# A change to a kernel

A Trainium2 kernel in raw Bass. Each change is traced through the code before it is run; then its result is given, and at the end why.

## The inputs

From the reference program:

~~~python
D_MODEL = 1024
BATCH = 1
SEQ = 128
DEPTH = 2
DEC_BATCH = 1
DEC_SEQ = 256
PAST_LEN = 128
GRID_W = 64
N_HEADS = 4
DK = D_MODEL // 8
DV = D_MODEL // 4
DK_TOT = N_HEADS * DK
DV_TOT = N_HEADS * DV
GATE_RANK = 16
GATE_TAU = 16.0
CHUNK = 64
N_GLA = (DEPTH + 1) // 2
N_MLSTM = DEPTH // 2
GLA_IN = 2 * DK_TOT + 2 * DV_TOT + 2 * GATE_RANK
MLSTM_IN = 2 * DK_TOT + 2 * DV_TOT + 4 * N_HEADS
N_GROUPS = 4
EXPERTS_PER_GROUP = 8
N_EXPERTS = N_GROUPS * EXPERTS_PER_GROUP
D_EXPERT = D_MODEL // 4
TOP_K_IN_GROUP = 2
DN_ALPHA = (2.0 * DEPTH) ** 0.25
DN_BETA = (8.0 * DEPTH) ** -0.25
LN_EPS = 1e-5
kernel_name = "hybrid_gla_mlstm_hmoe_diffusion_step"
F32 = jnp.float32
~~~

The reference program's inputs, by name, type and shape:

~~~text
x_prompt: float32 [1, 128, 1024]
x_sample: float32 [1, 256, 1024]
state_gla_S: float32 [1, 1, 2, 4, 128, 256]
state_mlstm_C: float32 [1, 1, 2, 4, 128, 256]
state_mlstm_n: float32 [1, 1, 2, 4, 128]
state_mlstm_m: float32 [1, 1, 2, 4]
c: float32 [1, 1024]
c_ctx: float32 [1024]
gla_w_in: float32 [1, 1024, 3104]
gla_w_gate: float32 [1, 2, 16, 512]
gla_b_gate: float32 [1, 2, 512]
gla_norm_g: float32 [1, 1024]
gla_w_out: float32 [1, 1024, 1024]
mlstm_w_in: float32 [1, 1024, 3088]
mlstm_b_gates: float32 [1, 4, 4]
mlstm_norm_g: float32 [1, 1024]
mlstm_w_out: float32 [1, 1024, 1024]
adaln_w: float32 [2, 1024, 6144]
adaln_b: float32 [2, 6144]
ln_g: float32 [2, 2, 1024]
ln_b: float32 [2, 2, 1024]
moe_w_group: float32 [2, 1024, 4]
moe_b_group: float32 [2, 4]
moe_w_expert: float32 [2, 1024, 32]
moe_b_expert: float32 [2, 32]
moe_w_gate: float32 [2, 32, 1024, 256]
moe_w_up: float32 [2, 32, 1024, 256]
moe_w_down: float32 [2, 32, 256, 1024]
~~~

## The kernel

This version passes the check below. Parts that the changes do not touch are left out, as marked.

~~~python
from contextlib import ExitStack
import numpy as np
import concourse.bass as bass
from concourse import mybir
F32 = mybir.dt.float32
BF16 = mybir.dt.bfloat16
I32 = mybir.dt.int32
ALU = mybir.AluOpType
ACT = mybir.ActivationFunctionType
AX = mybir.AxisListType.X
P = 128
D = 1024
KD = D // P
DEPTH = 2
N_CTX, N_LAT = 128, 256
N = N_CTX + N_LAT
NT = N // P
GRID_W = 64
H = 4
DK, DV = 128, 256
MV = DV // P
RANK = 16
TAU = 16.0
CH = 64
NCH = N // CH
NGRP, EPG = 4, 8
NE = NGRP * EPG
DE = 256
FE = DE // P
EPS = 1e-5
ALPHA = (2.0 * DEPTH) ** 0.25
CAP = 64
NS = 2 * N
NSP = NS + CAP
MAXJ = N // CAP - 1
MAXL = (NS - 1) // CAP
SC = NS // P
G = 2
PIECE = 2048
NPAIR = NE // G
FAR = NE * CAP
BLOCKS = N // CAP
CT = 4
MODN = PIECE // CT
MROUNDS = 6 * D // PIECE
BIG = 3.0e38
LATER_W = DEPTH * KD * (NGRP + NE)
SMALL_W = 4 * DEPTH * KD + 2 * KD + 2 * KD + KD // 2 * (N_LAT // GRID_W + GRID_W) + KD * 2 * RANK + 2 * H + LATER_W
TINY_W = 2 + 4 + DEPTH * (NGRP + NE)
STREAMS = ((0, 0, N_CTX), (1, N_CTX, N))
G_OUT = 2
PIECES = [("mod", 0, i) for i in range(18)] + [("in", 0, 1, 0)]
PIECES += [("mod", 0, i) for i in range(18, 21)] + [("in", 0, 1, j) for j in (1, 2)]
PIECES += [("mod", 0, i) for i in range(21, 24)] + [("in", 0, 2, 0)]
PIECES += [("mod", 1, i) for i in range(4)] + [("in", 0, 2, j) for j in (1, 2)]
# ... lines 56 to 68 stand in the diff
LATE_MODS = range(18, 24)
FRONT_BANK, COLUMN_BANK, FIRST_BANK = 5, 6, (0, 1, 2)
# ... lines 71 to 78 stand in the diff
LAST_BANK = (2, 6, 7)
ADDED = (1, 2, 0)
OUT_FILL = {(1, 0): ((0, (0, 1)),), (1, 1): ((0, (2, 3)),), (1, 2): ((1, (0, 1)),), (2, 1): ((1, (2, 3)),), (3, 1): ((0, (4, 5)),)}
HALF = D // 2
ROW_GROUPS = ((0,), (1, 2), (3, 4, 5))
X_SLOT = (2, 1, 0)
SC_FIRST = -(-(N + CAP) // P)
EARLY_SUMS, HIDDEN_SUMS, VALUE_SUMS = ((1, 0), (1, 1), (2, 1)), ((2, 0),), ((0, 0), (0, 1))
N_STATES = (10, 4)
FILL = (((), (3,), (5,), (6, 7)), (2, 4))
CHAIN = {(1, 0): (2, 3, 4, 5), (1, 1): (5, 4, 3, 2), (0, 0): (0, 1), (0, 1): (1, 0)}
CHAIN_ML = {(1, 0): (1, 2), (1, 1): (2, 1), (0, 0): (0,), (0, 1): (0,)}
def states_before(l, h):
    return N_STATES[0] * H * l + N_STATES[l] * h
def order(x):
    return ADDED if x % 2 else tuple(range(NT))
def turn_of(x, t):
    return x * NT + order(x).index(t)
def chain_steps(l):
    chain, out = (CHAIN, CHAIN_ML)[l], []
    for s in range(4):
        for lat, d in chain:
            if s < len(chain[lat, d]):
                out.append((lat, d, s, chain[lat, d][s], (not lat) or s < len(chain[lat, d]) - 1))
    return out
def state_places(l):
    past, out = {}, []
    for lat, d, s, n, more in chain_steps(l):
        if more:
            key = (6 + (n % 2, d)[l], 0)
            out.append((key, past.get(key)))
            past[key] = len(out) - 1
    return out
def is_neg(v):
    return isinstance(v, int) and v < 0
def backbone_step(nc, A, O):
    ctx = ExitStack()
    with ctx:
        def sb(name, shape, dt=F32):
            return ctx.enter_context(nc.sbuf_tensor(name, shape, dt))
        def sem(name):
            return ctx.enter_context(nc.semaphore(name))
        bank = [ctx.enter_context(nc.psum_tensor(f"bank{i}", [P, 512], F32)) for i in range(8)]
        ring = sb("ring", [P, G, 3, PIECE])
        small = sb("small", [P, SMALL_W])
        tiny = sb("tiny", [H, TINY_W])
        small_at, tiny_at = [0], [0]
        def packed(tile, at, parts, *dims):
            size = int(np.prod(dims))
            v = tile[0:parts, at[0]:at[0] + size]
            at[0] += size
            if len(dims) == 2:
                v = v.rearrange("p (a b) -> p a b", a=dims[0])
            if len(dims) == 3:
# ... lines 133 to 309 left out
        xcol = sb("xcol", [MAXL, 3])
        xdiag = sb("xdiag", [MAXL, 3, MAXL])
        xlist = sb("xlist", [P, 2 * MAXL])
        xcount = sb("xcount", [1, 1])
        xlisti = sb("xlisti", [1, 2 * MAXL + 1], I32)
        S = {n: sem(n) for n in (
            "small_in", "c_in", "state_in", "consts", "sc_zero", "front_in", "mod_sb", "mod_cols", "mod_ready", "h_ready", "gate_ps", "gate_ev",
            "bias_in", "gate_st", "tokens_in", "rows_in", "z_acc", "ln_var", "ln_std", "ln_coef", "hat_a", "hat_d", "turn_a", "turn_d",
            "ht_a", "ht_d", "x_new", "y_a", "y_d",
            "pj_ready", "pj_free", "gate_sp", "gate_d", "e_ready",
            "scaled", "am_sum", "qe_ready", "ot_ready", "ot_sb", "kt_ready", "kt_sb", "sc_ready", "am_ready", "num_ready", "ds_ready",
            "state_ready", "hvar", "hstd", "hcoef", "hnorm", "og_ready", "rd_ready", "num_cp",
            "fin_state",
            "h_out", "tok_ps", "tok_sb", "rt_ready", "list_col", "list_row", "gexp_in", "gexp", "assign", "ranks", "slots", "second", "lists", "diag_ready", "xg_first", "xg_ready",
            "cw_ready", "cw_step", "comb_done", "acc_done", "xs_ready", "gu_ready", "sg_ready", "hid_ready", "ht_ready", "ht_sb", "ya_ready", "yb_ready", "ya_sb", "yb_sb", "y_cut", "y_rest", "gate_mix",
            "rows_ready", "rows_out", "weight_ready", "colps", "colsb", "y_out", "m_out",
            "dve_step", "act_step", "pool_step", "heads_done", "gate_weights", "ml_consts")}
        late_at = sem("late_at")
        first_at = [sem(f"first_at{j}") for j in range(2)]
        spread_in = [sem(f"spread_in{b}") for b in range(2)]
        rows_at = [sem(f"rows_at{b}") for b in range(SC)]
        x_in = [sem(f"x_in{y}") for y in range(2)]
        out_state = [sem(f"out_state{b}") for b in range(2)]
        last_down = [sem(f"last_down{u}") for u in range(G)]
        used = [sem(f"used{j}") for j in range(3)]
        landed = [[sem(f"landed{u}_{j}") for j in range(3)] for u in range(G)]
        X = [{n: sem(f"x{n}{l}") for n in ("l0", "l1", "l2", "xs", "u0", "gu", "sg", "hid", "ht", "hts", "yb", "yas", "ybs", "cw", "cb")} for l in range(DEPTH)]
        early_w = SMALL_W - LATER_W
        SMALL = [(small[:, 0:early_w], A["small"][:, 0:early_w]), (tiny[:, :], A["tiny"])]
        N_SMALL = 16 * len(SMALL)
        N_CONST, N_STREAMS = 21, 2
        PJ_HEAD = 2 + NT
        PJ_FRONT = [1, 1]
        N_PJ_L0 = PJ_FRONT[0] + H * (PJ_HEAD + MV) - MV + 2 * NT + 2 * SC + 4
        PJ_END, PJ_QK = [], []
        for l in range(DEPTH):
            n = l * N_PJ_L0 + PJ_FRONT[l]
            PJ_END.append([n + (h + 1) * PJ_HEAD + max(h - 1, 0) * MV for h in range(H)])
            PJ_QK.append([PJ_END[l][h] - PJ_HEAD + 2 for h in range(H)])
        row_store = nc.dram_tensor("row_store", [H, 2, 2, N], F32).ap()
        h_store = [nc.dram_tensor(f"h_store{l}", [N, D], F32).ap() for l in range(DEPTH)]
        gate_store = nc.dram_tensor("gate_store", [2 * DEPTH, 2, D], F32).ap()
        def den_at(t):
            return (t + 1) % NT
        block = ctx.enter_context(nc.Block())
        @block.sync
        def _(sp):
            sp.dma_start(cT[:, :, :], A["cT"]).then_inc(S["c_in"], 16)
            def load(what, src, width=PIECE):
                g, j = AT[what]
                if g >= G:
                    sp.wait_ge(used[j], g - G + 1)
                sp.dma_start(ring[:, g % G, j, 0:width], src).then_inc(landed[g % G][j], 16)
            def load_first(j):
# ... lines 364 to 371 stand in the diff
                    if (l, n) == (1, 8):
                        g, j = AT["in", 0, 3, 0]
                        sp.wait_ge(landed[g % G][j], 16 * (g // G + 1))
                    load(what, A["w_mod"][l * MROUNDS * KD + n])
                    if l == 0 and n in (0, 2):
                        y = n // 2
                        sp.dma_start(xT[:, 4 * y:4 * y + 4, :], A["xT"][:, 4 * y:4 * y + 4, :]).then_inc(x_in[y], 16)
                    if (l, n) == (0, 1):
                        load_first(0)
                    if (l, n) == (0, 9):
                        load_first(1)
                        load_first(2)
                    if (l, n) == (0, 17):
# ... lines 385 to 397 stand in the diff
                            load_late(i)
                        sp.wait_ge(S["heads_done"], 1)
                        for i in (19, 20):
                            load_late(i)
                    continue
                if n > 0 or what[3] > 0:
                    continue
                g0 = EXP_AT[l]
                if l == 0:
                    sp.wait_ge(S["heads_done"], 1)
                assert g0 % G == 0
                p0 = l * NE // G
# ... lines 410 to 423 stand in the diff
                    if not (isinstance(i, int) and i == 0):
                        sp.wait_ge(S["yb_ready"], i + p0)
                    for u in range(G):
# ... lines 427 to 433 stand in the diff
                    sp.wait_ge(half, NT * (2 * l + 1))
                sp.wait_ge(rows_at[SC - 1], 16 * (l + 1))
                for u in range(G):
                    sp.wait_ge(landed[u][0], 16 * (g0 // G + 1))
                    sp.dma_start(early_up[u], A["w_moe"][(l * NE + G + u) * 3]).then_inc(landed[u][0], 16)
                sp.wait_ge(S["heads_done"], l + 1)
                sp.wait_ge(landed[0][1], 16 * (g0 // G + 1))
                sp.dma_start(early_up[2], A["w_moe"][(l * NE + G) * 3 + 1]).then_inc(landed[0][1], 16)
                for u in range(G):
                    sp.wait_ge(used[0], g0 + G)
                    sp.wait_ge(landed[u][0], 16 * (g0 // G + 2))
                    bring(2, u, 0)
                sp.wait_ge(S["gu_ready"], 1 + p0)
                bring(1, 1, 1)
                sp.wait_ge(landed[0][1], 16 * (g0 // G + 2))
                bring(2, 0, 1)
                down_weights(1)
                sp.wait_ge(S["gu_ready"], 2 + p0)
                bring(2, 1, 1)
                if l == 0:
                    sp.dma_start(st0[:, :, :], A["st_ml"]).then_inc(S["state_in"], 16)
                with sp.Fori(3, NE // G) as i:
                    up_weights(i)
                    down_weights(i - 1)
                for u in range(G):
                    sp.wait_ge(used[0], g0 + NE - G + u + 1)
                    sp.dma_start(ring[:, u, 0, :], A["w_moe"][(l * NE + NE - G + u) * 3 + 2]).then_inc(last_down[u], 16)
                sp.wait_ge(S["lists"], l + 1)
                n_ext = sp.value_load(xlisti[0:1, 2 * MAXL:2 * MAXL + 1], min_val=0, max_val=MAXL)
                with sp.If(n_ext > 0):
                    with sp.Fori(0, n_ext) as i:
                        e = sp.value_load(xlisti[0:1, bass.ds(i, 1)], min_val=0, max_val=NE - 1)
                        for j, freed in enumerate(("u0", "gu", "yb")):
                            sp.wait_ge(X[l][freed], i + 1)
                            sp.dma_start(ring[:, 0, X_SLOT[j], :],
                                         A["w_moe"][bass.ds((e + l * NE) * 3 + j, 1)].rearrange("a p n -> p (a n)"))\
                              .then_inc(X[l][f"l{j}"], 16)
                sp.wait_ge(used[2], g0 + NE)
            for i, t in enumerate(order(3)):
                sp.wait_ge(S["y_d"], i + 1)
                sp.dma_start(O["y_hi"][:, t, :], xtok[:, t, HALF:D]).then_inc(S["y_out"], 16)
                sp.wait_ge(S["y_a"], i + 1)
                sp.dma_start(O["y_lo"][:, :, t * P:(t + 1) * P], hT[:, 0:KD // 2, t * P:(t + 1) * P]).then_inc(S["y_out"], 16)
            sp.wait_ge(S["y_out"], 16 * 2 * NT)
        @block.gpsimd
        def _(pool):
            steps = [0]
            def own(ins):
                steps[0] += 1
                ins.then_inc(S["pool_step"], 1)
                pool.wait_ge(S["pool_step"], steps[0])
            def bring_bias(l, r):
                pool.dma_start(biasrow, A["modbias"][l * MROUNDS + r]).then_inc(S["bias_in"], 16)
            def store_gate(l, y):
# ... lines 488 to 497 left out
            def affine(x):
                pool.wait_ge(S["rows_in"], 32 * (x + 1))
                for t in order(x):
# ... lines 501 to 504 left out
                    pool.sem_inc(S["x_new"], 1)
# ... lines 506 to 622 left out
        def _(pe):
# ... lines 624 to 632 left out
            def mm(out, lhsT, rhs, start, stop):
                ins = pe.matmul(out, lhsT, rhs, start=start, stop=stop, skip_group_check=True)
                if read_pieces and start and not stop:
                    ins.then_inc(used[read_pieces.pop()], 1)
                return ins
            n_ds = [0]
            def piece(*what):
                if what[0:3] == ("in", 0, 0):
                    pe.wait_ge(first_at[1], 2 * 16)
                    return first_in[what[3]]
                gg, j = AT[what]
                pe.wait_ge(landed[gg % G][j], 16 * (gg // G + 1))
                return ring[:, gg % G, j, :]
            def mod_piece(l, i):
# ... lines 647 to 652 left out
                for c in range(CT):
                    ins = pe.matmul(b[c * P // CT:(c + 1) * P // CT, :], scT[:, k, :], w[:, c, :],
                                    start=k == 0, stop=k == KD - 1, skip_group_check=True)
                    if c == 0 and read_pieces:
                        ins.then_inc(used[read_pieces.pop()], 1)
                if not late:
                    ins.then_inc(used[AT["mod", l, i][1]], 1)
            def front_mod(k):
                j = AT["mod", 0, k][1]
# ... lines 662 to 669 left out
                ins.then_inc(used[j], 1)
# ... lines 671 to 709 left out
            def project_half(l, h, i):
# ... lines 711 to 716 left out
                if n < 2:
# ... lines 718 to 720 left out
                    if i == 3:
                        read_pieces.append(AT["in", l, h, 0][1])
                else:
# ... lines 724 to 727 left out
                    if n == PJ_HEAD - 1 and (l, h) != (0, 0):
                        read_pieces.append(AT["in", l, h, 1 + i % 2][1])
# ... lines 730 to 764 left out
                        ins = mm(bank[5 + d][:, c], ec[:, d * H + h, c], ea[:, d * H + h, c], True, True)
                    ins.then_inc(S["sc_ready"], 1)
                turn_keys(1)
                if h == 0:
                    for i in range(15, 18):
                        mod_piece(0, i)
                project(0, h + 1, 0)
                mod_turn(*divmod(h + 1, MROUNDS))
                if h >= 1:
                    turn_out(0, h - 1)
                pe.wait_ge(S["pj_free"], PJ_END[0][h])
                pe.wait_ge(S["am_sum"], h + 1)
                if h == 0:
                    pe.wait_ge(S["mod_ready"], 2)
                for t in range(NT):
                    mm(bank[2 + t // 2][:, t % 2 * DV:(t % 2 + 1) * DV], am_sum[:, t * P:(t + 1) * P], vt[:, b, t, 0:DV], t % 2 == 0, False)
                pe.wait_ge(S["kt_sb"], 2 * h + 2)
                pe.wait_ge(S["state_in"], 16)
                def inter(d, n, src):
                    q = slice((n % 2) * CH, (n % 2 + 1) * CH)
                    t = n // 2
                    return mm(bank[2 + t // 2][q, t % 2 * DV:(t % 2 + 1) * DV], ed[:, d * H + h, n * CH:(n + 1) * CH], src[:, 0:DV], False, False)
                def fill(s):
                    for i in FILL[0][s]:
                        project_half(0, h + 1, i)
                    if s == 1 and h == 0:
                        for i in range(18, 21):
                            mod_piece(0, i)
                    if s == 1 and h in (1, 2):
                        later_mods(h, range(8 * h - 8, 8 * h - 4))
                if h == H - 1:
                    pe.wait_ge(S["pj_free"], n_pj[0])
                chain(h, inter, fill).then_inc(S["num_ready"], 1)
                project(0, h + 1, PJ_HEAD - 1)
                if h == 0:
                    for i in range(21, 24):
                        mod_piece(0, i)
                if h in (1, 2):
                    later_mods(h, range(8 * h - 4, 8 * h))
            def attend_mlstm(h):
                b = h % 2
                pe.wait_ge(S["state_ready"], states_before(1, h))
                pe.wait_ge(S["pj_free"], PJ_QK[1][h])
                if h >= 1:
                    pe.wait_ge(S["kt_sb"], 2 * H + h)
                    pe.wait_ge(S["am_ready"], 2 * H + 2 * h)
                for t in range(NT):
                    ins = pe.transpose(bank[7][:, t * P:(t + 1) * P], kT[:, b, t * P:(t + 1) * P], ident[:, :])
                ins.then_inc(S["kt_ready"], 1)
                for t in range(NT):
                    c = slice(t * P, (t + 1) * P)
                    ins = mm(bank[6][:, c], kT[:, b, c], qT[:, b, c], True, True)
                ins.then_inc(S["sc_ready"], 1)
                if h >= 1:
                    project(1, h + 1, 0)
                    turn_out(1, h - 1)
                    pe.wait_ge(S["num_cp"], h)
                if h == H - 1:
                    pe.wait_ge(S["pj_free"], n_pj[0])
                    out_products(1, 0, 0, range(4))
                pe.wait_ge(S["pj_free"], PJ_END[1][h])
                pe.wait_ge(S["kt_sb"], 2 * H + h + 1)
                pe.wait_ge(S["state_in"], 32)
                def den(d, rows, t, left, right):
                    n = DV + den_at(t)
                    return mm(bank[3 + 2 * d][rows, n:n + 1], left, right[:, DV:DV + 1], False, False)
                def main(d, rows, t, left, right, start):
                    if t == NT - 1:
                        return mm(bank[3 + 2 * d][rows, 0:DV + 1], left, right, start, False)
                    return mm(bank[2 + 2 * d][rows, t * DV:(t + 1) * DV], left, right[:, 0:DV], start and t == 0, False)
                for d in range(2):
                    pe.wait_ge(S["am_ready"], 2 * H + 2 * h + d + 1)
                    for t in (2, 0, 1):
                        main(d, slice(0, P), t, am[:, d, t * P:(t + 1) * P], vt[:, b, t, :], True)
                        if t < 2:
                            den(d, slice(0, P), t, am[:, d, t * P:(t + 1) * P], vt[:, b, t, :])
                places = state_places(1)
                base = states_before(1, h)
                def outer(lat):
                    for d in range(2):
                        n = CHAIN_ML[lat, d][0]
                        (bk, col), taken_by = places[n_ds[0] - base]
                        if taken_by is not None:
                            pe.wait_ge(S["state_ready"], base + taken_by + 1)
                        mm(bank[bk][:, col:col + DV + 1], ktok[:, d, n, :], vt[:, b, n, :], True, True).then_inc(S["ds_ready"], 1)
                        n_ds[0] += 1
                def inter(s):
                    for d in range(2):
                        t = CHAIN_ML[1, d][s]
                        if s == 1:
                            pe.wait_ge(S["state_ready"], base + d + 1)
                        src = st0[:, d * H + h, :] if s == 0 else st[:, 2 + d, 1, :]
                        left = qe[:, d, t * P:(t + 1) * P]
                        if t < NT - 1:
                            den(d, slice(0, P), t, left, src)
                        ins = main(d, slice(0, P), t, left, src, False)
# ... lines 861 to 866 stand in the diff
                for n in range(1, PJ_HEAD):
                    project(1, h + 1, n)
            def chain(h, inter, fill):
                b = h % 2
                places = state_places(0)
                base = states_before(0, h)
                made = {}
                steps = chain_steps(0)
                for s in range(4):
                    fill(s)
                    if h == H - 1:
                        for y, ks in OUT_FILL.get((s, 0), ()):
                            out_products(0, 0, y, ks)
                    for lat in (1, 0):
                        here = [(d, n, more) for la, d, x, n, more in steps if la == lat and x == s]
                        if (h, s, lat) == (H - 1, 0, 0):
                            later_mods(h, (16, 17))
                        if h == H - 1:
                            for y, ks in OUT_FILL.get((s, 2 - lat), ()):
                                out_products(0, 0, y, ks)
                        if lat == 0 and s < 2:
                            project_half(0, h + 1, FILL[1][s])
                        if here and (s > 0 or lat):
                            if s > 0:
                                for d, n, more in here:
                                    pe.wait_ge(S["state_ready"], made[lat, d, s - 1])
                            for d, n, more in here:
                                ins = inter(d, n, st0[:, d * H + h, :] if s == 0 else st[:, 2 * lat + d, s % 2, :])
                        make = [(d, n) for d, n, more in here if more]
                        for i, (d, n) in enumerate(make):
                            taken_by = places[n_ds[0] + i - base][1]
                            if taken_by is not None:
                                pe.wait_ge(S["state_ready"], base + taken_by + 1)
                        for d, n in make:
                            (bk, col), _ = places[n_ds[0] - base]
                            q = slice((n % 2) * CH, (n % 2 + 1) * CH)
                            mm(bank[bk][:, col:col + DV], ktok[q, d, n // 2, :], vt[q, b, n // 2, 0:DV], True, True).then_inc(S["ds_ready"], 1)
                            n_ds[0] += 1
                            made[lat, d, s] = n_ds[0]
                return ins
            def out_products(l, t, y, ks):
                b = bank[OUT_BANK[2 * t + y]]
                for k in ks:
                    j = PIECE_OF[k]
                    w = piece("out", l, y, j)
                    at = k - sum(OUT_K[:j])
                    ins = mm(b[:, :], oT[:, k, t * P:(t + 1) * P], w[:, at * HALF:(at + 1) * HALF], k == 0, k == KD - 1)
                    j = AT["out", l, y, j][1]
# ... lines 915 to 921 stand in the diff
                    b = bank[OUT_BANK[2 * t + y] if x % 2 == 0 else HAT_BANK[t] + y]
                    pe.wait_ge(S[("hat_a", "hat_d")[y]], turn_of(x, t) + 1)
                    for k in range(4):
                        ins = pe.transpose(b[:, k * P:(k + 1) * P], ztok[:, t, (4 * y + k) * P:(4 * y + k + 1) * P], ident[:, :])
                    ins.then_inc(S[("turn_a", "turn_d")[y]], 1)
            def logits(l, t):
                w = NGRP + NE
                c = slice(t * w, (t + 1) * w)
                mm(bank[5][:, c], ones[0:1, :], brt[0:1, l, :], True, False)
                for k in range(KD):
                    if k % 4 == 0:
                        pe.wait_ge(S[("ht_a", "ht_d")[k // 4]], 2 * l * NT + t + 1)
                    ins = mm(bank[5][:, c], hT[:, k, t * P:(t + 1) * P], wrt[:, l, k, :], False, k == KD - 1)
                if t == NT - 1:
                    ins.then_inc(S["rt_ready"], 1)
            def out_projection(l):
                pe.wait_ge(S["state_ready"], states_before(l, H))
                out_products(l, 0, 1, range(4 * (1 - l), 6))
                if l == 1:
                    out_products(1, 0, 0, range(4, 6))
                pe.wait_ge(S["small_in"], N_SMALL + 16)
                for y in range(2):
                    out_products(l, 1, y, range(6))
                pe.wait_ge(S["og_ready"], l * H + H)
                for m in range(MV):
                    for t in range(NT):
                        ins = pe.transpose(bank[TURN_BANK[m]][:, t * P:(t + 1) * P], num[:, t, m * P:(m + 1) * P], ident[:, :])
                    ins.then_inc(S["ot_ready"], 1)
                pe.wait_ge(S["ot_sb"], (l + 1) * MV)
                for t in range(2):
                    for y in range(2):
                        out_products(l, t, y, range(6, KD))
                out_products(l, 2, 0, range(4))
                turn_hat(2 * l, 0)
                out_products(l, 2, 0, range(4, KD))
                out_products(l, 2, 1, range(2))
                turn_hat(2 * l, 1)
                out_products(l, 2, 1, range(2, KD))
                logits(l, 0)
                logits(l, 1)
                turn_hat(2 * l, 2)
                if l == 0:
                    mod_piece(1, 18)
                logits(l, 2)
                if l == 0:
                    mod_piece(1, 19)
                    mod_piece(1, 20)
            def route(l):
                for t in range(NT):
                    for q in range(2):
                        b = pj()
                        for k in range(4):
                            ins = pe.transpose(b[:, k * P:(k + 1) * P], hT[:, 4 * q + k, t * P:(t + 1) * P], ident[:, :])
                        ins.then_inc(S["pj_ready"], 1)
# ... lines 976 to 1088 left out
            def experts(l):
                g0 = EXP_AT[l]
                p0 = l * NE // G
                assert not read_pieces
                at = lambda i: i * 16 + 16 * (g0 // G + 1)
                def up_first(i):
                    steady = not isinstance(i, int) or i > 1
                    pe.wait_ge(S["xs_ready"], i + (p0 + 1))
                    if steady:
                        pe.wait_ge(S["hid_ready"], i + p0)
                    if steady or i == 1:
                        pe.wait_ge(S["ya_sb"], i + p0 - (1 if steady else 0))
                    for u in range(G):
                        pe.wait_ge(landed[u][0], at(i))
                    up_half(0, used[0], early_up if isinstance(i, int) and i == 1 else None)
                def up_second(i):
                    for u in range(G):
                        pe.wait_ge(landed[u][1], at(i))
                    up_half(1, None, [early_up[2], ring[:, 1, 1, :]] if isinstance(i, int) and i == 1 else None).then_inc(S["gu_ready"], 1)
                def turn_step(i):
                    pe.wait_ge(S["hid_ready"], i + (p0 + 1))
                    if not (isinstance(i, int) and i == 0):
                        pe.wait_ge(S["yb_sb"], i + p0)
                    pe.sem_inc(used[1], G)
                    turn_hidden(S["ht_ready"])
                def down_step(i):
                    pe.wait_ge(S["ht_sb"], i + (p0 + 1))
                    for u in range(G):
                        pe.wait_ge(landed[u][2], at(i))
                    if not (isinstance(i, int) and i == 0):
                        pe.wait_ge(S["hid_ready"], i + (p0 + 2))
                    down(0, S["ya_ready"])
                    down(1, S["yb_ready"])
                def add_step(i):
                    pe.wait_ge(S["cw_ready"], i + (l * (NPAIR - 1) + 1))
                    add_parts(S["comb_done"])
                    pe.sem_inc(used[2], G)
# ... lines 1126 to 1129 left out
                turn_step(0)
                down_step(0)
                up_first(1)
                up_second(1)
                pe.wait_ge(S["pj_free"], n_pj[0])
                add_input(l, VALUE_SUMS)
                with pe.Fori(2, NPAIR - 1) as i:
                    up_first(i)
                    turn_step(i - 1)
                    up_second(i)
                    add_step(i - 2)
                    down_step(i - 1)
                up_first(NPAIR - 1)
                turn_step(NPAIR - 2)
                up_second(NPAIR - 1)
                add_step(NPAIR - 3)
                pe.wait_ge(S["ht_sb"], p0 + NPAIR - 1)
                pe.wait_ge(S["hid_ready"], p0 + NPAIR)
                pe.sem_inc(used[1], G)
                turn_hidden(S["ht_ready"])
                pe.sem_inc(X[l]["gu"], 1)
                for u in range(G):
                    pe.wait_ge(landed[u][2], at(NPAIR - 2))
                down(0, S["ya_ready"])
                pe.wait_ge(S["ht_sb"], p0 + NPAIR)
                down(1, S["yb_ready"])
                for u in range(G):
                    pe.wait_ge(last_down[u], 16 * (l + 1))
                pe.wait_ge(S["ya_sb"], p0 + NPAIR - 1)
                down(0, S["ya_ready"], 0, turned=hidT_last)
                pe.wait_ge(S["yb_sb"], p0 + NPAIR - 1)
                pe.sem_inc(X[l]["u0"], 1)
                down(1, S["yb_ready"], 0, turned=hidT_last)
                pe.wait_ge(S["lists"], l + 1)
                n_ext = pe.value_load(xlisti[0:1, 2 * MAXL:2 * MAXL + 1], min_val=0, max_val=MAXL)
                add_step(NPAIR - 2)
                add_pair((S["ya_sb"], S["yb_sb"]), NPAIR + p0, X[l]["cb"])
                pe.sem_inc(S["comb_done"], 1)
                for u in range(G):
                    pe.sem_inc(landed[u][2], 16)
                pe.sem_inc(X[l]["yb"], 1)
                with pe.If(n_ext > 0):
                    with pe.Fori(0, n_ext) as i:
                        pe.wait_ge(X[l]["xs"], i + 1)
                        pe.wait_ge(X[l]["l0"], i * 16 + 16)
                        extra_up(0, X[l]["u0"])
                        pe.wait_ge(X[l]["l1"], i * 16 + 16)
                        extra_up(1, X[l]["gu"])
                        pe.wait_ge(X[l]["hid"], i + 1)
                        turn_hidden(X[l]["ht"])
                        pe.wait_ge(X[l]["hts"], i + 1)
                        pe.wait_ge(X[l]["l2"], i * 16 + 16)
                        extra_down(X[l]["yb"])
                        pe.wait_ge(X[l]["cw"], i * 4 + 4)
# ... lines 1184 to 1191 stand in the diff
                    front()
                    pe.wait_ge(S["consts"], N_CONST)
                    pe.wait_ge(S["pj_free"], 1)
                    pe.wait_ge(S["gate_weights"], 16)
                    for d in range(2):
                        if d == 1:
                            mod_piece(0, KD + 1)
                            pe.wait_ge(S["gate_ev"], H)
                        for h in range(H):
                            r = slice(h * 2 * RANK, (h + 1) * 2 * RANK)
                            mm(bank[4 + h][:, 0:N], wgate[r, d, :], glow[r, :], True, True).then_inc(S["gate_ps"], 1)
                else:
                    pe.wait_ge(S["gate_weights"], 16 + 64)
                    b = pj()
                    for k in range(KD):
                        if k % 4 == 0:
                            pe.wait_ge(S[("ht_a", "ht_d")[k // 4]], 2 * NT)
                        ins = mm(b[:, 0:N], wgt[:, k, :], hT[:, k, :], k == 0, k == KD - 1)
                    ins.then_inc(S["pj_ready"], 1)
                for n in range(0 if l else 2, PJ_HEAD):
                    project(l, 0, n)
                    if l == 0 and n == 2:
                        for i in range(10, 13):
                            mod_piece(0, i)
                    if l == 0 and n == 3:
                        for i in range(13, 15):
                            mod_piece(0, i)
                if l == 1:
                    pe.wait_ge(S["ml_consts"], 3 + 2)
                    pe.wait_ge(S["rows_ready"], 1)
                    for y, r in enumerate((urow, ulr, mir)):
                        for d in range(2):
                            for t in range(NT):
                                i = (y * 2 + d) * NT + (den_at(t) if y == 2 else t)
                                pe.transpose(bank[7][:, i * H:(i + 1) * H], r[0:H, d, t * P:(t + 1) * P], ident[0:H, 0:H])
                    for h in range(H):
                        ins = mm(bank[7][:, 96 + h * 2 * NT:96 + (h + 1) * 2 * NT], rowsel[:, h, :],
                                 decr[:, :, :].rearrange("p a b -> p (a b)"), True, True)
                    ins.then_inc(S["colps"], 1)
                    project(1, 1, 0)
                    pe.wait_ge(S["colsb"], 1)
                for h in range(H):
                    (attend_gla if l == 0 else attend_mlstm)(h)
                pe.wait_ge(S["num_ready"], (l + 1) * H)
                pe.sem_inc(S["heads_done"], 1)
                out_projection(l)
                route(l)
                gather(l)
                experts(l)
                if l == 0:
                    for t in order(1):
                        turn_hat(1, t)
                else:
                    for t in order(3):
# ... lines 1246 to 1250 left out
        def _(act):
# ... lines 1252 to 1381 left out
            def front_rows(k):
                g, j = AT["mod", 0, k]
                act.wait_ge(used[j], g + 1)
# ... lines 1385 to 1401 left out
            for l in range(DEPTH):
# ... lines 1403 to 1484 left out
                for s in range(SC):
                    for q in range(2):
                        free(f(xg[:, 4 * q:4 * q + 4, s * P:(s + 1) * P], pj()[:, :].rearrange("p (a c) -> p a c", a=4), ACT.Copy))
                    if s == SC_FIRST - 1:
                        act.wait_ge(S["pj_free"], n_pj[0])
                        act.sem_inc(S["xg_first"], 1)
# ... lines 1491 to 1493 left out
                act.sem_inc(S["xg_ready"], 1)
                e0 = l * NE
                p0 = l * NE // G
                def gate(i):
                    act.wait_ge(S["gu_ready"], i + (p0 + 1))
                    f(sg, bank[6][:, 0:DE], ACT.Silu).then_inc(S["sg_ready"], 1)
                def keep_hidden(i, place=hidT):
                    act.wait_ge(S["ht_ready"], i + (p0 + 1))
                    f(place.rearrange("p a b -> p (a b)"), bank[7][:, 0:FE * P], ACT.Copy).then_inc(S["ht_sb"], 1)
                def cut_rows(i):
                    first = isinstance(i, int) and i == 0
                    if not first:
                        act.wait_ge(S["comb_done"], i + p0)
                    for y in range(2):
                        c = slice(y * HALF, (y + 1) * HALF)
                        act.wait_ge(S[("ya_sb", "yb_sb")[y]], i + (p0 + 1))
# ... lines 1510 to 1514 left out
                def mix_gates(i):
                    act.wait_ge(S["cw_step"], i * 6 + 6 * (p0 + 1))
# ... lines 1517 to 1557 left out
        def _(dve):
# ... lines 1559 to 1568 left out
            def mod_rows(l, r):
                if (l, r) == (1, MROUNDS - 1):
                    dve.wait_ge(S["tok_ps"], len(ROW_GROUPS))
                else:
                    g, j = AT["mod", l, r * KD + KD - 1]
                    dve.wait_ge(used[j], g + 1)
# ... lines 1575 to 1578 left out
            def mod_columns(l, r):
# ... lines 1580 to 1586 left out
                dve.sem_inc(S["mod_ready"], 1)
# ... lines 1588 to 1642 left out
            def states(l, h, n_ds, between):
                step = 0
                for lat, d, s, n, more in chain_steps(l):
                    if not more:
                        continue
# ... lines 1648 to 1691 left out
            def denominators(h, d):
# ... lines 1693 to 1697 left out
                if d == 0:
                    dve.sem_inc(S["rd_ready"], 1)
# ... lines 1700 to 1707 left out
            def gates(y):
# ... lines 1709 to 1723 left out
                dve.sem_inc(S["gate_d"], 1)
# ... lines 1725 to 1737 left out
            for l in range(DEPTH):
                if l == 0:
# ... lines 1740 to 1745 left out
                    dve.sem_inc(S["mod_ready"], 1)
# ... lines 1747 to 1754 left out
                else:
                    dve.wait_ge(S["pj_free"], N_PJ_L0 + 1)
                    own(dve.tensor_tensor(graw[0:H], graw[0:H], bgt[:, :].unsqueeze(2).broadcast_to([H, 4, N]), ALU.add))
                    dve.sem_inc(S["gate_d"], 1)
# ... lines 1759 to 1797 left out
                    dve.sem_inc(S["gate_d"], 1)
# ... lines 1799 to 1821 left out
                for h in range(H):
                    b = h % 2
                    if l == 0:
# ... lines 1825 to 1845 left out
                        dve.sem_inc(S["fin_state"], 1)
# ... lines 1847 to 1854 left out
                    else:
# ... lines 1856 to 1870 left out
                        dve.sem_inc(S["fin_state"], 1)
# ... lines 1872 to 1875 left out
                if l == 1:
                    dve.sem_inc(S["fin_state"], 1)
# ... lines 1878 to 1904 left out
                dve.sem_inc(S["gexp_in"], 1)
# ... lines 1906 to 1914 left out
                dve.sem_inc(S["gexp_in"], 1)
# ... lines 1916 to 1931 left out
                dve.sem_inc(S["gexp_in"], 1)
# ... lines 1933 to 1938 left out
                for n, group in enumerate(ROW_GROUPS):
# ... lines 1940 to 1948 left out
                    dve.sem_inc(S["slots"], 1)
# ... lines 1950 to 1978 left out
                dve.sem_inc(S["diag_ready"], 1)
                e0 = l * NE
                p0 = l * NE // G
                def take(off, u):
                    return dve.tensor_copy(xs[:, :, u * CAP:(u + 1) * CAP], xg[:, :, bass.ds(off, CAP)])
                def bring_x(i):
                    off = [dve.value_load(offi[0:1, bass.ds(i * G + u, 1)], min_val=0, max_val=NS) for u in range(G)]
                    if isinstance(i, int) and i < 2:
                        dve.wait_ge(S[("xg_first", "xg_ready")[i]], l + 1)
                    if not (isinstance(i, int) and p0 + i == 0):
                        dve.wait_ge(S["gu_ready"], i + p0)
# ... lines 1990 to 2005 left out
                for y, what in enumerate((eidx[:, :, :], start, jcap[:, :, :])):
                    own(dve.scalar_tensor_tensor(out=pick, in0=key, scalar=rank_f[:, 0:1], in1=what, op0=ALU.is_equal, op1=ALU.mult))
# ... lines 2008 to 2010 left out
                dve.sem_inc(S["list_col"], 1)
                def keep_hidden(i):
                    dve.wait_ge(S["sg_ready"], i + (p0 + 1))
# ... lines 2014 to 2017 left out
                def keep_y(i):
                    first = isinstance(i, int) and i == 0
# ... lines 2020 to 2023 left out
                    dve.wait_ge(S["ya_ready"], i + (p0 + 1))
                    if not first:
                        dve.wait_ge(S["comb_done"], i + p0)
                    gated(bank[6][:, :], 0).then_inc(S["ya_sb"], 1)
                    dve.wait_ge(S["yb_ready"], i + (p0 + 1))
                    gated(bank[7][:, :], 1).then_inc(S["yb_sb"], 1)
                def cut_y(i):
# ... lines 2031 to 2036 left out
                    last = isinstance(i, int) and i == NPAIR - 2
# ... lines 2038 to 2046 left out
                def keep_last_y():
                    for y, (got, done) in enumerate((("ya_ready", "ya_sb"), ("yb_ready", "yb_sb"))):
                        c = slice(y * HALF, (y + 1) * HALF)
                        dve.wait_ge(S[got], p0 + NPAIR)
# ... lines 2051 to 2062 left out
                def pair_weights(i):
                    done = i * 6 + 6 * p0
# ... lines 2065 to 2076 left out
                dve.sem_inc(S["lists"], 1)
# ... lines 2078 to 2125 left out
                dve.sem_inc(S["acc_done"], 1)
# ... lines 2127 to 2135 left out
def kernel(x_prompt, x_sample, state_gla_S, state_mlstm_C, state_mlstm_n, state_mlstm_m, c, c_ctx,
# ... lines 2137 to 2164 left out
    for w in (gla_w_out, mlstm_w_out):
        for q in range(G_OUT):
# ... lines 2167 to 2214 left out
    A = {n: nc.dram_tensor("in_" + n, a.shape, mybir.dt.from_np(a.dtype), kind="ExternalInput").ap() for n, a in ins.items()}
    O = {n: nc.dram_tensor("out_" + n, s, F32, kind="ExternalOutput").ap() for n, s in outs.items()}
# ... lines 2217 to 2221 left out
~~~

## The check

Each version is built for the chip and then run in the instruction-level simulator with its race detector on. The run must end, and the outputs must be finite and agree with the reference within bounds. A version can fail by a data race, a semaphore race, a deadlock, NaN or inf, wrong values, a read of memory that it has not written, or a refusal by the build. The simulator fills memory that was never written with NaN and refuses most reads of bytes that still belong to an earlier tile. The race detector takes semaphore waits and drains, with what follows from them, as order. Queue order serves between TensorE's matmuls and transposes, except in the row-tile case below; on another engine it does not order a compute instruction's write after an earlier compute instruction's read, whatever the distance. It also counts as data races, when nothing orders them, two engines on one PSUM bank and 32-partition quadrant, reads included; two matmuls from different row tiles of one tiling mode into one bank and quadrant; and two Pool instructions in which different Q7 cores both read or both write the same 16 partitions, the cores being counted from each operand's start partition. A wait on an engine's compute instruction covers its earlier compute instructions. Most reads of SBUF or PSUM bytes last written under another tensor's name are refused, padding included.

## Change 1, to the kernel above

~~~diff
--- before.py
+++ after.py
@@ -56,13 +56,14 @@
 PIECES += [("mod", 1, i) for i in range(4, 8)] + [("in", 0, 3, 0)]
 PIECES += [("mod", 1, i) for i in range(8, 12)] + [("in", 0, 3, j) for j in (1, 2)]
 PIECES += [("mod", 1, i) for i in range(12, 18)]
-PIECES += [("out", 0, q, j) for q in range(G_OUT) for j in range(3)]
+PIECES += [("out", 0, q, j) for q in range(G_OUT) for j in range(2)]
 N_EARLY = len(PIECES)
 PIECES += [("exp", 0, e, j) for e in range(NE) for j in range(3)]
 PIECES += [("in", 1, h, j) for h in range(H) for j in range(3)]
-PIECES += [("out", 1, q, j) for q in range(G_OUT) for j in range(3)]
+PIECES += [("skip", 1, 0, j) for j in range(2)]
+PIECES += [("out", 1, q, j) for q in range(G_OUT) for j in range(2)]
 PIECES += [("exp", 1, e, j) for e in range(NE) for j in range(3)]
-LAP = 3
+LAP = 5
 AT = {what: divmod(n + LAP, 3) for n, what in enumerate(PIECES)}
 EXP_AT = [AT["exp", l, 0, 0][0] for l in range(DEPTH)]
 assert all(AT["exp", l, 0, 0][1] == 0 and EXP_AT[l] % G == 0 for l in range(DEPTH))
@@ -71,8 +72,8 @@
 FRONT = KD - 1
 MOD_BANK = {(0, 1): 3, (0, 2): 4, (1, 0): 4, (1, 1): 4, (1, 2): 4}
 AFTER = ((0, 3), (1, 0), (1, 3))
-OUT_K = (4, 2, 2)
-PIECE_OF = (0, 0, 0, 0, 1, 1, 2, 2)
+OUT_K = (4, 4)
+PIECE_OF = (0, 0, 0, 0, 1, 1, 1, 1)
 OUT_BANK = (0, 1, 6, 7, 2, 3)
 TURN_BANK = (3, 5)
 HAT_BANK = (6, 2, 4)
@@ -364,8 +365,8 @@
                 sp.dma_start(first_in[j], A["w_in"][j]).then_inc(first_at[min(j, 1)], 16)
             def load_late(i):
                 sp.dma_start(late_home[i - LATE_MODS[0]], A["w_mod"][MROUNDS * KD + i]).then_inc(late_at, 16)
-            for j in range(3):
-                sp.sem_inc(landed[0][j], 16)
+            for n in range(LAP):
+                sp.sem_inc(landed[n // 3][n % 3], 16)
             for what in PIECES:
                 kind, l, n = what[0:3]
                 if kind == "mod":
@@ -385,13 +386,18 @@
                         sp.wait_ge(S["pj_ready"], 3)
                         sp.dma_start(st0[:, :, 0:DV], A["st_gla"]).then_inc(S["state_in"], 16)
                     continue
+                if kind == "skip":
+                    g, j = AT[what]
+                    sp.wait_ge(used[j], g - G + 1)
+                    sp.sem_inc(landed[g % G][j], 16)
+                    continue
                 if kind == "in":
                     load(what, A["w_in"][(l * H + n) * 3 + what[3]])
                     continue
                 if kind == "out":
                     at = sum(OUT_K[:what[3]])
                     load(what, A["w_out"][l * G_OUT + n, :, at * HALF:(at + OUT_K[what[3]]) * HALF], OUT_K[what[3]] * HALF)
-                    if (l, n, what[3]) == (0, G_OUT - 1, 2):
+                    if (l, n, what[3]) == (0, G_OUT - 1, 1):
                         sp.wait_ge(S["kt_ready"], 2 * H)
                         sp.wait_ge(S["og_ready"], H - 1)
                         for i in (18, 21, 22, 23):
@@ -410,14 +416,16 @@
                 def bring(i, u, j):
                     sp.dma_start(ring[:, u, j, :], A["w_moe"][bass.ds((l * NE + G * i + u) * 3 + j, 1)].rearrange("a p n -> p (a n)"))\
                       .then_inc(landed[u][j], 16)
+                def first_up_weights():
+                    for u in range(G):
+                        for j in range(2):
+                            sp.wait_ge(used[j], g0 + u - G + 1)
+                            bring(0, u, j)
                 def up_weights(i):
                     for u in range(G):
                         sp.wait_ge(used[0], G * i + (g0 + u - G + 1))
                         bring(i, u, 0)
-                    if isinstance(i, int) and i == 0:
-                        sp.wait_ge(used[1], g0)
-                    else:
-                        sp.wait_ge(S["gu_ready"], i + p0)
+                    sp.wait_ge(S["gu_ready"], i + p0)
                     for u in range(G):
                         bring(i, u, 1)
                 def down_weights(i):
@@ -427,7 +435,7 @@
                         if isinstance(i, int) and i == 0:
                             sp.wait_ge(used[2], g0 + u - G + 1)
                         bring(i, u, 2)
-                up_weights(0)
+                first_up_weights()
                 down_weights(0)
                 sp.wait_ge(S["x_new"], NT * (2 * l + 1))
                 for half in (S["ht_a"], S["ht_d"]):
@@ -861,6 +869,10 @@
                     return ins
                 outer(1)
                 pe.wait_ge(S["qe_ready"], h + 1)
+                if h == H - 1:
+                    for j in range(2):
+                        pe.wait_ge(used[j], AT["skip", 1, 0, j][0])
+                        pe.sem_inc(used[j], 1)
                 inter(0)
                 outer(0)
                 inter(1).then_inc(S["num_ready"], 1)
@@ -915,7 +927,7 @@
                     if k == KD - 1:
                         ins.then_inc(S["z_acc"], 1)
                     if t == NT - 1:
-                        if k in (3, 5, 7):
+                        if k in (3, 7):
                             read_pieces.append(j) if k == KD - 1 else ins.then_inc(used[j], 1)
             def turn_hat(x, t):
                 for y in range(2):
@@ -1184,8 +1196,8 @@
                         extra_add(X[l]["yas"], X[l]["ybs"], i + 1, X[l]["cb"])
                 pe.wait_ge(S["acc_done"], l + 1)
                 pe.sem_inc(used[2], G)
-            for j in range(3):
-                pe.sem_inc(used[j], 1)
+            for n in range(LAP):
+                pe.sem_inc(used[n % 3], 1)
             pe.wait_ge(S["front_in"], 1)
             for l in range(DEPTH):
                 if l == 0:
~~~

### Trace

**Step 1, the hunks in order.**
1. `PIECES`: output weights go from 3 pieces per half to 2 in both layers. Two `("skip", 1, 0, j)` entries are added, and `LAP` goes from 3 to 5. The `AT` values of the early pieces and of the output pieces move (ring slot, column, `landed`, `used`).
2. `OUT_K` becomes (4, 4) and `PIECE_OF` has four 0s and four 1s.
3. SP pre-increments `landed` for five positions.
4. SP handles `skip`, and the late-load trigger becomes `(0, G_OUT - 1, 1)`.
5. SP gets `first_up_weights` in place of `up_weights(0)`.
6. In head 3 of layer 1, PE waits on `used[0]` and `used[1]` and increments each.
7. `out_products` frees pieces at `k in (3, 7)`.
8. PE pre-increments `used` for five positions.

**Step 2, positions.** Counting the list: 18+1+3+2+3+1+4+2+4+1+4+2+6 = 51 entries precede the output pieces.
- Before: 51+6 = 57, and 57+3 = 60, so `EXP_AT[0]` = 20.
- After: 51+4 = 55, and 55+5 = 60, again 20 with column 0.
- Layer 0 experts take positions 60 to 155 and layer 1's `in` takes 156 to 167 (g 52 to 55).
- Skip takes 168 and 169 (g 56, j 0 and 1). Out takes 170 to 173: (56,2), (57,0), (57,1), (57,2).
- Experts of layer 1 start at 174, which is g 58, j 0.

The `EXP_AT` asserts hold. A piece is 4*512 = 2048 elements, exactly `PIECE`.

**Step 3, start of the ring.** Positions 0 to 4 are (0,0), (0,1), (0,2), (1,0), (1,1). SP gives 16 to `landed[0][0..2]` and `landed[1][0..1]`. PE leaves `used` at 2, 2, 1.
- First piece, n=0: position 5, g=1, j=2. There is no `used` wait, and the reader wants `landed[1][2]` at 16, which its DMA brings.
- n=1: g=2, j=0. It waits for `used[0]` at 1, which the pre-increment gives, and its reader wants 32 = 16 + 16.
- n=4: g=3, j=0. It waits for 2, also given.
- n=7: g=4, j=0. It waits for 3, which needs n=1 to be read.

Could a reader meet 32 too early? Only one DMA exists per slot before its reader, and the SP increment supplies just the first 16, so no.

**Step 4, do readers in the early part free in the order expected?** The old column was n mod 3 and the new one is (n+2) mod 3, so the same entries still share a column in the same order; only the column's name, and for two of the columns the lap number, differ. A load still waits for the entry six places earlier. `front_rows` waits `used[j]` at g+1: for mod 0 that is 2 = 1+1, for mod 1 it is 3 = 2+1. `mod_rows` takes its numbers from `AT` likewise. Lines 662-669 of `front_mod` are left out; its shown line takes `j` from `AT`.

**Step 5, output pieces of layer 0.** n=51 to 54 stand at (18,2), (19,0), (19,1), (19,2). Their loads need n=45 to 48, which are mod(1,12) to mod(1,15), read by `later_mods(h, range(8 * h - 4, 8 * h))` at h=2. The fills of head 3 begin after that: `OUT_FILL` (1,0) uses k 0 and 1 of half 0, and (3,1) uses k 4 and 5, so piece (0,0,1). For k=4, `at = k - sum(OUT_K[:1])` = 0; for k=7 it is 3, inside the piece. SP waits for `kt_ready` and `heads_done` only after all four loads, so head 3 does not depend on those waits.

**Step 6, freeing at t=2.** Half 0: k=3 increments `used[2]` directly (g 18, to 19). k=7 appends column 0, and `out_products(l, 2, 1, range(2))` pops it on its k=0 matmul, giving `used[0]` = 20. Half 1: k=3 gives `used[1]` = 20. k=7 appends column 2, popped by the first matmul of `logits(l, 0)` (start, no stop), giving `used[2]` = 20. Could k=3 carry two increments? `mm` adds its own only when `start`, which is k=0. The list is empty at `assert not read_pieces`.

**Step 7, expert loads of layer 0.** `first_up_weights` waits `used[0]`, `used[1]` at 19 for slot 0 and 20 for slot 1; `down_weights(0)` waits `used[2]` at 19 and 20. The occupants of slot 1 are exactly the pieces at g 19, and all counts are reached in step 6. Is the removed wait `used[1] >= g0` missed? The loop's u=1, j=1 wait is 20, the same number. Steady calls of `up_weights` start at 3 and keep the `gu_ready` wait. `landed`: ten laps per slot fill 160, and `at(0)` = 16*(10+1) = 176, so the count fits. Each expert column adds 32 to `used`, ending at 52, the g of head 0 in layer 1.

**Step 8, the skip on SP.** It waits `used[0]`, `used[1]` at 56-2+1 = 55, so g 54 (head 2) has been read. It then adds 16 to `landed[0][j]`. The DMA of g 54 has landed, since its reader waited for it, so no increments mix. Next, out(1,0,0) needs `used[2]` at 55, also head 2's.

Could PE's early `out_products(1, 0, 0, range(4))` starve, standing before PE's skip lines? It needs only `landed[0][2]` at 16*29. The load needs 55s, and head 2's pieces are freed by the matmuls run up to the end of `attend_mlstm(2)`, so it does not.

**Step 9, the skip on PE.** `pe.wait_ge(used[j], AT["skip", 1, 0, j][0])` wants 56, so in(1,3,0) and in(1,3,1) must be counted. Are they only pending in `read_pieces`? Head 3's projections are emitted in `attend_mlstm(2)`. At most a column 1 and a column 2 entry can be left over. Before the wait come start-without-stop matmuls: k=0 of `out_products`, then `main` for t=2 and t=0 with d=0 and again with d=1. That is five pops, enough. Lines 711-727 are partly left out, but the printed appends are one for column 0 at `i == 3` and those at `n == PJ_HEAD - 1`. The wait orders the sequencer's increment after the matmuls' increments, so 57 has one origin.

**Step 10, layer 1 to the experts.** out(1,0,1) and out(1,1,0) wait for 56 on columns 0 and 1; out(1,1,1) waits for `used[2]` at 56, met by the pop of in(1,3,2). At t=2 the counts reach 58 in all columns: 57+1, 57+1, 56+2. `first_up_weights` with g0 = 58 waits 57, 57, 58, 58. Slot 0 of columns 0 and 1 held in(1,2,·), long read. `landed[0][0]` with the skip stands at 29 laps, and experts expect `at(0)` = 16*30. Without the skip's 16 this would hang; it is there.

**Step 11, other dependents.** The `(1, 8)` guard takes g and j from `AT`: n=38, (14,1), `landed[0][1]` at 128, the eighth lap of an even slot, which is right. `last_down` and the extras address slots directly, after EXP positions that did not move. Buffer definitions in lines 133 to 309 are left out and give no printed conflict.

**Step 12, weighing.** No fault was found. The riskiest new access is the layer 1 expert load into slot 0 of columns 0 and 1, whose lap is only simulated. `pe.wait_ge(used[j], AT["skip", 1, 0, j][0])` followed by the increment closes it, with `sp.sem_inc(landed[g % G][j], 16)` matching on the other side. The forecast is a pass.

Verdict before the run: it passes the check (chance of passing: 91 in 100).

### Result

The version passed the check. It also gave the right result on a Trainium2 chip.

## Why change 1 passed

A near version deadlocked:

~~~text
DeadlockException: Deadlock detected!
simulate(): machine quiescent with 18 timeline(s) still parked — deadlock:
  core 0 I-2854: parked on SemWait { wait: SyncWait { sync_type: semaphore, id: 218, ant_name: Some("used1"), wait_mode: sem_ge_imm, wait_value: Some(56), wait_reg: None }, receive_overhead_ns: 12 }
  core 0 I-393: parked on SemWait { wait: SyncWait { sync_type: semaphore, id: 218, ant_name: Some("used1"), wait_mode: sem_ge_imm, wait_value: Some(56), wait_reg: None }, receive_overhead_ns: 0 }
[cut]
~~~

From that version to this one:

~~~diff
--- before.py
+++ after.py
@@ -829,7 +829,4 @@
                     pe.wait_ge(S["num_cp"], h)
                 if h == H - 1:
-                    for j in range(2):
-                        pe.wait_ge(used[j], AT["skip", 1, 0, j][0])
-                        pe.sem_inc(used[j], 1)
                     pe.wait_ge(S["pj_free"], n_pj[0])
                     out_products(1, 0, 0, range(4))
@@ -873,4 +870,8 @@
                 outer(1)
                 pe.wait_ge(S["qe_ready"], h + 1)
+                if h == H - 1:
+                    for j in range(2):
+                        pe.wait_ge(used[j], AT["skip", 1, 0, j][0])
+                        pe.sem_inc(used[j], 1)
                 inter(0)
                 outer(0)
~~~

The fragile place is head 3 of layer 1, where PE waits on `used[j]` for 56 and then adds the skipped piece's own increment. The freeing of an input piece can be deferred. `read_pieces.append(AT["in", l, h, 1 + i % 2][1])` only notes the column, and in layer 1 the increment rides on a later matmul that passes `if read_pieces and start and not stop`. The rule comes from the code: such a wait must stand behind a matmul that carries the pending increment.

The near version put the loop before `out_products(1, 0, 0, range(4))`. The printed matmuls just before it are the score products, `True, True`, which carry nothing. Piece ("in", 1, 3, 1) is at position 166, lap 55 of column 1, so its increment makes `used[1]` 56. PE parked in front of the matmul that would have carried it. The message shows `used1` parked at 56 on I-2854 and I-393: likely PE's loop, and SP's load of ("out", 1, 1, 0) at (57, 1), which also wants 57-2+1 = 56. The message names no engine.

In this version the loop follows `pe.wait_ge(S["qe_ready"], h + 1)`. By then the k=0 product and four `main` matmuls (t=2 and t=0 for each d) have offered five carriers, so 56 is reached.

The trace in hindsight. The forecast was right. Step 9 decided it: it asked whether the column 1 entry was only pending and counted five start-without-stop matmuls before the wait, which recounts correctly as 1 + 2 + 2. The near version puts the wait ahead of those carriers and stops on the same value, 56. Recounted and agreeing: 51 entries, bases 60 and 174, out at (56,2) to (57,2), 58 in all three columns, 29 laps against 16*30. Step 9 leaned on partly hidden projection lines, and the passing run settles that doubt, as it does the hidden part of `front_mod` in step 4.

To carry over. When a wait on a buffer-free count is added to a queue whose increments are deferred to later instructions of that same queue, check that a carrier for every pending increment is issued before the wait.
